# A change to a kernel

A Trainium2 kernel in raw Bass. Each change is traced through the code before it is run; then its result is given, and at the end why.

## The inputs

From the reference program:

~~~python
D_MODEL = 1024
BATCH = 1
SEQ = 1024
DEPTH = 2
DEC_BATCH = 8
DEC_SEQ = 16
PAST_LEN = 512
CHUNK = 64
Q_BLOCK = 128
N_A = DEPTH // 2
N_B = DEPTH - N_A
M_HEADS = 4
M_DK = D_MODEL // (2 * M_HEADS)
M_DV = D_MODEL // M_HEADS
M_QK = M_HEADS * M_DK
M_V = M_HEADS * M_DV
M_PROJ = 2 * M_QK + M_V + D_MODEL + 2 * M_HEADS
DA_HEADS = 8
DA_DH = D_MODEL // (2 * DA_HEADS)
DA_Q = DA_HEADS * 2 * DA_DH
FFN_HIDDEN = -(-8 * D_MODEL // (3 * 256)) * 256
N_BUCKETS = 32
MAX_DISTANCE = 128
EPS = 1e-6
kernel_name = 'yoco_mlstm_diffattn_stream_step'
_drawn_inputs = setup_inputs
def setup_inputs(seed: int = 0) -> dict:
    key = jax.random.key(seed)
    ks = jax.random.split(key, 32)
    nrm = lambda k, shape, s=1.0: jax.random.normal(k, shape, jnp.float32) * s
    D = D_MODEL
    b_gate = jnp.concatenate([nrm(ks[10], (N_A, M_HEADS), 0.1),
                              3.0 + 3.0 * jax.random.uniform(ks[11], (N_A, M_HEADS), jnp.float32)], axis=-1)
    return {
        'x_prompt': nrm(ks[0], (BATCH, SEQ, D)),
        'x_sample': nrm(ks[1], (DEC_BATCH, DEC_SEQ, D)),
        'state_C': nrm(ks[2], (N_A, DEC_BATCH, M_HEADS, M_DV, M_DK), 0.5),
        'state_n': nrm(ks[3], (N_A, DEC_BATCH, M_HEADS, M_DK)),
        'state_m': nrm(ks[4], (N_A, DEC_BATCH, M_HEADS)),
        'cache_k': nrm(ks[5], (DEC_BATCH, PAST_LEN, DA_HEADS, 2, DA_DH)),
        'cache_v': nrm(ks[6], (DEC_BATCH, PAST_LEN, DA_HEADS, 2 * DA_DH)),
        'norm_g': 1.0 + nrm(ks[7], (DEPTH, 4, D), 0.02),
        'mlstm_w_in': nrm(ks[8], (N_A, D, M_PROJ), D ** -0.5),
        'mlstm_b_gate': b_gate,
        'mlstm_g_head': 1.0 + nrm(ks[12], (N_A, M_HEADS, M_DV), 0.02),
        'mlstm_w_out': nrm(ks[13], (N_A, M_V, D), M_V ** -0.5),
        'kv_g': 1.0 + nrm(ks[14], (D,), 0.02),
        'kv_w': nrm(ks[15], (D, 2 * DA_Q), D ** -0.5),
        'rel_bias': nrm(ks[16], (N_BUCKETS, DA_HEADS), 0.5),
        'diff_w_q': nrm(ks[17], (N_B, D, DA_Q), D ** -0.5),
        'diff_lam_q1': nrm(ks[18], (N_B, DA_DH), 0.1),
        'diff_lam_k1': nrm(ks[19], (N_B, DA_DH), 0.1),
        'diff_lam_q2': nrm(ks[20], (N_B, DA_DH), 0.1),
        'diff_lam_k2': nrm(ks[21], (N_B, DA_DH), 0.1),
        'diff_g_head': 1.0 + nrm(ks[22], (N_B, 2 * DA_DH), 0.02),
        'diff_w_o': nrm(ks[23], (N_B, DA_Q, D), DA_Q ** -0.5),
        'ffn_w_in': nrm(ks[24], (DEPTH, D, 2 * FFN_HIDDEN), D ** -0.5),
        'ffn_w_out': nrm(ks[25], (DEPTH, FFN_HIDDEN, D), FFN_HIDDEN ** -0.5),
    }
def setup_inputs(seed=0):
    import zlib
    import numpy as np
    out = dict(_drawn_inputs(seed))
    spreads = {}
    factors = {'kv_g': 2.873, 'diff_g_head': 6.0}
    for name, (base, spread) in spreads.items():
        noise = np.random.default_rng([zlib.crc32(name.encode()), seed]).standard_normal(out[name].shape)
        drawn = base * np.exp(spread * noise) if base else spread * noise
        out[name] = __import__('jax').numpy.asarray(drawn.astype(out[name].dtype))
    for name, factor in factors.items():
        out[name] = (out[name] * factor).astype(out[name].dtype)
    return out
~~~

## The kernel

This version passes the check below. Parts that the changes do not touch are left out, as marked.

~~~python
from contextlib import ExitStack
import math
import numpy as np
import concourse.bass as bass
from concourse import mybir
F32 = mybir.dt.float32
F32R = mybir.dt.float32r
ALU = mybir.AluOpType
ACT = mybir.ActivationFunctionType
AX_X = mybir.AxisListType.X
P = 128
D = 1024
SEQ = 1024
NB = 8
SL = 16
PAST = 512
T = SEQ + NB * SL
NT = T // P
KT = D // P
# ... lines 20 to 22 left out
MH = 4
DK = 128
DV = 256
# ... lines 26 to 35 left out
C_ID, C_ONE, C_MP, C_MS = 0, 128, 256, 384
C_SELH = 512
C_SELL = C_SELH + MH * P
# ... lines 39 to 43 left out
C_N = C_SUM + 64
# ... lines 45 to 100 left out
def build(nc, x_prompt, x_sample, state_C, state_n, state_m, cache_k, cache_v, norm_g, mlstm_w_in,
# ... lines 102 to 105 left out
    with ctx, nc.allow_non_contiguous_dma(reason="a few gates, stabilisers and tables of rows"):
        def sem(name):
            return ctx.enter_context(nc.semaphore(name))
        base = -(-nc.sbuf_base // 32) * 32
        FB = KT * T * 4
        def at(name, off, shape, dt=F32):
            return nc.alloc_sbuf_tensor_at(name, shape, dt, offset=off)
        class Region:
            def __init__(self, lo, hi):
                self.at, self.hi = lo, hi
            def __call__(self, name, shape, dt=F32):
                n = 4 * int(np.prod(shape[1:]))
                t = at(name, self.at, shape, dt)
                self.at += -(-n // 32) * 32
                assert self.at <= self.hi, (name, self.at, self.hi)
                return t
        F0 = at("F0", base, [P, KT, T])
        F1 = at("F1", base + FB, [P, KT, T])
# ... lines 124 to 127 left out
        WRAW = [keep(f"WRAW{s}", [P, 8, P]) for s in range(2)]
        WHI = [keep(f"WHI{s}", [P, 8, P], F32R) for s in range(2)]
        WLO = [keep(f"WLO{s}", [P, 8, P], F32R) for s in range(2)]
        CST = keep("CST", [P, C_N])
# ... lines 132 to 143 left out
        RT = keep("RT", [P, NT])
        W = (keep.at, nc.sbuf_usable_end)
        r = Region(*W)
        ACC = r("ACC", [P, T])
        SQ = [r(f"SQ{i}", [P, T]) for i in range(2)]
        RQ = at("RQ", r.at, [P, TQ])
        XN = [r(f"XN{i}", [P, T]) for i in range(2)]
        r = Region(XB, XB + 2 * FB)
        ACCX = r("ACCX", [P, T])
        SQX = [r(f"SQX{i}", [P, T]) for i in range(2)]
        XT = at("XT", XB + FB, [P, NT, D])
        r = Region(*W)
        XL = [r(f"XL{i}", [P, D]) for i in range(3)]
        r = Region(*W)
        HHI = r("HHI", [P, 2, T], F32R)
        HLO = r("HLO", [P, 2, T], F32R)
        SG = r("SG", [P, NC, TC])
        HF = r("HF", [P, NC, TC])
        r = Region(*W)
        IG = r("IG", [MH, T])
        LF = r("LF", [MH, T])
        BR = r("BR", [MH, T])
        RR = r("RR", [MH, T])
        ROWS = r("ROWS", [P, T])
        NSV = r("NSV", [P, NT, P])
        M0 = r("M0", [MH, 20])
        r = Region(XB, XB + 2 * FB)
        C0N = r("C0N", [P, NB * MH, 2, DK])
        VN = [r(f"VN{i}", [P, MH, DV]) for i in range(2)]
        KN = r("KN", [P, MH, DK])
        KW = r("KW", [P, MH, DK])
        CT = r("CT", [P, MH, DV])
        CTN = r("CTN", [P, MH])
        COL = r("COL", [P, P])
        RM = r("RM", [P, MH, P])
# ... lines 179 to 185 stand in the diff
        N08 = r("N08", [NB, MH, DK])
        WS = r("WS", [P, MH, 16])
        WS8 = r("WS8", [NB, MH])
        WB = r("WB", [P, MH, NB])
# ... lines 190 to 199 stand in the diff
        KC = [r(f"KC{i}", [P, 4, 4, P]) for i in range(2)]
        VC = [r(f"VC{i}", [P, 4, 4, P]) for i in range(2)]
        r2 = Region(vp_at, vp_at + 4 * SEQ * D // P)
        KC += [r2(f"KC{i}", [P, 4, 4, P]) for i in range(2, 4)]
        VC += [r2(f"VC{i}", [P, 4, 4, P]) for i in range(2, 4)]
        r2 = Region(r.at, r.at + 4 * DH * NEAR)
        BIAS = r("BIAS", [P, DH, NEAR])
        VNW = [r2(f"VNW{i}", [SL, 4, P]) for i in range(4)]
        r = Region(W[0] + 8192, W[1])
        NSA = r("NSA", [P, NT, P])
        RAWB = r("RAWB", [P, DH, NEAR])
        VTA = r("VTA", [P, T])
        r = Region(*W)
        ST = r("ST", [P, 24, DH])
# ... lines 214 to 219 left out
        SSQ = r("SSQ", [P, 2, DH])
# ... lines 221 to 224 left out
        r = Region(*A)
        P0 = [r(f"P0{j}", [P, SEQ]) for j in range(2)]
        P1 = [r(f"P1{j}", [P, SEQ]) for j in range(2)]
        PTS = [r(f"PTS{j}", [P, SEQ // P, P]) for j in range(2)]
        W_OUT = U0["out_a"] % 2
        P0.append(at("P02", base + 4 * FB + 4096 * W_OUT, [P, SEQ]))
        BROW = [at(f"BROW{j}", base + 4 * FB + 8192 * (1 + j) + 4096 * (1 - W_OUT), [P, SEQ]) for j in range(2)]
        r = Region(*A)
        QZ = r("QZ", [P, NB, DH, 32])
# ... lines 234 to 244 left out
        PS = ctx.enter_context(nc.psum_tensor("PS", [P, 8, 512], F32))
# ... lines 246 to 251 left out
        ident = CST[:, C_ID:C_ID + P]
        ones = CST[:, C_ONE:C_ONE + P]
# ... lines 254 to 304 left out
        nt_cp = sem("nt_cp")
        nsv_sent = sem("nsv_sent")
        m_out = sem("m_out")
        sg_ready = sem("sg_ready")
        hf_ready = sem("hf_ready")
        hh_ready = sem("hh_ready")
        h_ready = sem("h_ready")
        def bc(ap, n):
            return bass.AP(ap.tensor, ap.offset, [list(x) for x in ap.ap] + [[0, n]])
        def rep(ap, n):
            a = [list(x) for x in ap.ap]
            return bass.AP(ap.tensor, ap.offset, [a[0], [0, n]] + a[1:])
        def updated(eng, n, k):
            eng.wait_ge(res_ready[k % 2], n * KT // 2 + k // 2 + 1)
# ... lines 319 to 328 stand in the diff
        l_num = sem("l_num")
        l_cup = sem("l_cup")
        l_ht = sem("l_ht")
        l_kn = sem("l_kn")
        l_col = sem("l_col")
        l_rm = sem("l_rm")
        l_e = sem("l_e")
        l_wt = sem("l_wt")
        l_kw = sem("l_kw")
        l_isb = sem("l_isb")
        l_hn = sem("l_hn")
        l_ss = sem("l_ss")
        l_rstd = sem("l_rstd")
        l_fac = sem("l_fac")
        l_sc = sem("l_sc")
        l_out = sem("l_out")
        l_ct = sem("l_ct")
        c_tr = sem("c_tr")
        c_cp = sem("c_cp")
        c_used = sem("c_used")
        c_kw = sem("c_kw")
        c_up = sem("c_up")
        c_new = sem("c_new")
        n_tr = sem("n_tr")
        n_cp = sem("n_cp")
        l_qm = sem("l_qm")
        l_wb = sem("l_wb")
        l_zero = sem("l_zero")
        pc_tr = sem("pc_tr")
        pc_cp = sem("pc_cp")
        st_out = sem("st_out")
        NSAM = NT - 1
        NBH = NB * MH
        ST_OUT = 16 * (3 + 2 * MH)
        CI, CA, CM, CW = 0, 32, 64, 96
        def heads(ap):
            return ap.rearrange("p (h t) -> p h t", h=MH)
        def mlstm_pool(pool):
            for i in range(NT):
                pool.wait_ge(l_ss, i + 1)
                pool.tensor_tensor(DEN[:, 6, :], DEN[:, 5, :], HALF[:, 0:MH], ALU.pow).then_inc(l_rstd, 1)
        def mlstm_pe(pe):
            pe.wait_ge(group_free[G0["out_m"] % 2], G0["out_m"] // 2 + 1)
            pe.wait_ge(group_free[(G0["out_m"] + 1) % 2], (G0["out_m"] + 1) // 2 + 1)
            pe.wait_ge(gate_act, 3)
# ... lines 374 to 456 stand in the diff
                    pe.wait_ge(c_cp, g - 1)
                for n in (2 * g, 2 * g + 1):
                    for v in range(2):
# ... lines 460 to 468 stand in the diff
                h = 2 * g // NB
                if 2 * g % NB == 0:
                    pe.wait_ge(l_qm, h + 1)
# ... lines 472 to 498 stand in the diff
        def mlstm_act(act):
            def load_v(i):
                act.dma_start(VN[i % 2][:, :, :], vsc[:, i, :].rearrange("p (h v) -> p h v", h=MH)).then_inc(v_landed[i % 2], 16)
            act.wait_ge(nsv_sent, 16 + 32 * UNITS["v_m"])
            act.wait_ge(group_ready, G0["out_m"])
            load_v(0)
            act.dma_start(N0R[:, :], state_n.rearrange("a b h k -> (a b h) k")).then_inc(c_landed, 16)
            act.wait_ge(c_landed, 16)
            load_v(1)
# ... lines 508 to 514 stand in the diff
            def exps(i):
                act.wait_ge(l_rm, i + 1)
                act.wait_ge(l_col, i + 1)
                for h in range(MH):
                    a = act.activation(EE[:, h, :], RM[:, h, :], ACT.Exp, bias=COL[:, CA + h:CA + h + 1], scale=-1.0)
                a.then_inc(l_e, 1)
            def state_part(i):
                act.wait_ge(l_inter, i + 1)
                for h in range(MH):
                    a = act.activation(ISB[:, h, :], PS[:, h // 2, (h % 2) * DV:(h % 2 + 1) * DV], ACT.Copy,
                                       scale=COL[:, CI + h:CI + h + 1])
                a.then_inc(l_isb, 1)
# ... lines 527 to 539 stand in the diff
                    act.wait_ge(c_tr, g + 1)
                    if g >= 2:
                        act.wait_ge(c_used, g - 1)
                    act.activation(C0T[g % 2][:, :, :], PS[:, 2 + g % 2, :].rearrange("p (b v) -> p b v", b=2),
                                   ACT.Copy).then_inc(c_cp, 1)
            keys(0)
# ... lines 546 to 568 stand in the diff
            act.wait_ge(n_cp, 3)
            act.dma_start(s_n.rearrange("a b h k -> (a b) h k"), N08[:, :, :]).then_inc(st_out, 16)
            for h in range(MH):
                act.wait_ge(c_new, NB // 2 * (h + 1))
                src = C0N[:, :, :, :].rearrange("p (b h) v k -> p b h v k", h=MH)[:, :, h]
                for v in range(2):
                    act.dma_start(s_C[0, :, h, v * P:(v + 1) * P].rearrange("b p k -> p b k"), src[:, :, v]).then_inc(st_out, 16)
            act.wait_ge(st_out, ST_OUT)
        def mlstm_dve(dve):
            dve.wait_ge(group_ready, G0["out_m"])
            dve.memset(CT[:, :, :], 0.0)
# ... lines 580 to 637 stand in the diff
                dve.tensor_tensor(DEN[:, 3, :], DEN[:, 1, :], DEN[:, 2, :], ALU.max)
                dve.drain()
                dve.tensor_tensor(DEN[:, 3, :], DEN[:, 3, :], COL[:, CM:CM + MH], ALU.max)
# ... lines 641 to 660 stand in the diff
            def gated(i):
                dve.wait_ge(l_ht, i + 1)
                for m in range(KT):
                    w = dve.scalar_tensor_tensor(F0[:, m, tile(i)], PS[:, B_NUM + m // 4, (m % 4) * P:(m % 4 + 1) * P],
                                                 GM[:, m:m + 1], F0[:, m, tile(i)], ALU.mult, ALU.mult)
                w.then_inc(l_out, 1)
# ... lines 667 to 690 stand in the diff
                    h, b = n // NB, n % NB
                    w = dve.tensor_scalar(KWB[g % 2][:, n % 2, :], KN[:, h, :], WB[:, h, b:b + 1], None, ALU.mult)
# ... lines 693 to 710 stand in the diff
            if which == "m":
                act.wait_ge(l_out, NT)
                act.wait_ge(c_new, NBH // 2)
                high(F0)
            else:
                act.wait_ge(o_done, 1)
                high(F1)
        def low_plain(dve, low, which):
            src, n = (F0, 1) if which == "m" else (F1, 5)
            if which == "m":
                dve.wait_ge(st_out, ST_OUT)
            for k in range(KT):
                low(n, k, src[:, k, :])
# ... lines 724 to 792 left out
        def tables_sp(sp):
            sp.wait_ge(x_split, 5 * KT)
            sp.wait_ge(tb_out, 16)
            sp.dma_start(RAWB[:, :, :], bass.AP(TB.tensor, 0, [[1, P], [TBL, DH], [1, NEAR]])).then_inc(at_const, 16)
# ... lines 797 to 802 left out
            for n, v in enumerate((lam_q1, lam_k1, lam_q2, lam_k2)):
                sp.dma_start(LQ[:, n, :], bass.AP(v.tensor, v.offset, [[0, P], [1, 64]])).then_inc(at_const, 16)
# ... lines 805 to 836 left out
        def attention_pool(pool):
            def bias_row_of(n):
# ... lines 839 to 841 left out
                pool.tensor_copy(BROW[n % 2][:, SEQ - NEAR:], BIAS[:, n % DH, :]).then_inc(bias_row, 1)
            def normed(i):
# ... lines 844 to 849 left out
                pool.tensor_tensor(o, o, bc(RSTD[:, i % 2, :], P), ALU.mult).then_inc(a_on, 1)
# ... lines 851 to 861 left out
        def attention_pe(pe):
# ... lines 863 to 968 left out
            def s_turn(m):
# ... lines 970 to 974 left out
                pe.transpose(PS[0:SL, 7, 0:P], PSM[:, PAST:PAST + SL], ident).then_inc(s_pt, 1)
# ... lines 976 to 1015 left out
        def attention_act(act):
# ... lines 1017 to 1022 left out
            def copies(n):
# ... lines 1024 to 1027 left out
                act.activation(PTS[n % 2][:, 0:nk, :].rearrange("p k q -> p (k q)"), PS[:, 6, 0:nk * P], ACT.Copy).then_inc(a_cp, 1)
            def copies_wide(n):
                nk = n // DH + 1
                act.wait_ge(a_ptb, wides(n))
                act.activation(PTS[n % 2][:, 4:nk, :].rearrange("p k q -> p (k q)"), PS[:, 6, 0:(nk - 4) * P], ACT.Copy).then_inc(a_cpb, 1)
            def outs(n):
# ... lines 1034 to 1038 left out
                act.activation(JNK[:, :], PS[:, 7, 0:P], ACT.Square, scale=stat(n, 8),
                               accum_out=SSQ[:, i % 2, h:h + 1])
# ... lines 1041 to 1058 left out
            def s_keys(m):
# ... lines 1060 to 1062 left out
                act.activation(KTS[:, 0:2, :], PS[:, 0:2, :], ACT.Copy).then_inc(s_kta, 1)
            s_keys(0)
            for m in range(NM):
# ... lines 1066 to 1076 left out
                act.activation(PTC[:, :, :], PS[:, 6, :].rearrange("p (t r) -> p t r", t=4), ACT.Copy).then_inc(s_pta, 1)
            act.wait_ge(s_od, NM)
            act.activation(SQS[:, :].rearrange("p (h t) -> p h t", h=DH), F1[:, :, SEQ:T], ACT.Square).then_inc(e_sq, 1)
            act.wait_ge(e_sum, 1)
            act.activation(RSS[:, :], PS[:, 0:2, :].rearrange("p b c -> p (b c)"), ACT.Ln, bias=EPSC[:, 0:1],
                           scale=1.0 / P)
            act.drain()
            act.activation(RSS[:, :], RSS[:, :], ACT.Exp, scale=-0.5).then_inc(e_rt, 1)
        def attention_dve(dve):
# ... lines 1086 to 1120 left out
            def combine(n):
# ... lines 1122 to 1131 left out
                dve.scalar_tensor_tensor(p0[:, 0:w], p1[:, 0:w], stat(n, 10), p0[:, 0:w], ALU.mult, ALU.add).then_inc(a_c, 1)
            def out_half(c):
                i, half = c // 2, c % 2
                dve.wait_ge(o_tr, c + 1)
                dve.tensor_scalar(F1[:, 4 * half:4 * half + 4, tile(i)], PS[:, 7, :].rearrange("p (k q) -> p k q", k=4), LAM[:, 7:8], None, ALU.mult).then_inc(o_cp, 1)
# ... lines 1137 to 1160 left out
            def s_scale(m):
# ... lines 1162 to 1164 left out
                dve.tensor_scalar(ON[:, :], PS[:, 7, P:2 * P], stat(m, 8), LAM[:, 6:7], ALU.mult, ALU.mult).then_inc(s_on, 1)
            def s_out(m):
                b, hg = m // 2, m % 2
                dve.wait_ge(s_ot, m + 1)
                dve.tensor_copy(F1[:, 4 * hg:4 * hg + 4, SEQ + b * SL:SEQ + (b + 1) * SL],
                                PS[:, 7, 2 * P:2 * P + 64].rearrange("p (h q) -> p h q", q=SL)).then_inc(s_od, 1)
            s_keys(0)
            for m in range(NM):
# ... lines 1173 to 1179 left out
                dve.scalar_tensor_tensor(stat(m, 4), stat(m, 0), stat(m, 2), NEG[:, 0:1], ALU.max, ALU.mult).then_inc(s_m_, 1)
# ... lines 1181 to 1190 left out
                dve.tensor_copy(PTN[:, :], PS[0:SL, 7, 0:P]).then_inc(s_ptd, 1)
# ... lines 1192 to 1220 left out
        def store_y_pe(pe):
            def turn(n):
# ... lines 1223 to 1232 left out
                dst = y_pair(kind, i)
# ... lines 1234 to 1250 left out
        def store_y_act(act):
            for i in range(3, NT):
                act.wait_ge(y_tr, y_turned("x", i))
                act.activation(XT[:, i, :], y_pair("x", i), ACT.Copy).then_inc(y_xa, 1)
            act.wait_ge(nsv_sent, VSTORED)
        def store_y_dve(dve):
# ... lines 1257 to 1260 left out
            dve.tensor_scalar(RT[:, :], PS[:, Y_E + 2, 0:NT], 1.0 / D, EPS, ALU.mult, ALU.add).then_inc(y_mean, 1)
# ... lines 1262 to 1271 left out
        def store_y_pool(pool):
            pool.wait_ge(y_mean, 1)
            pool.tensor_tensor(RT[:, :], RT[:, :], bc(HALF[:, 0], NT), ALU.pow).then_inc(y_rstd, 1)
        def store_y_sp(sp):
            for i in range(NT):
                sp.wait_ge(y_cp, i + 1)
                sp.dma_start(yp[:, i, :] if i < NT - 1 else ys, XL[i % 3][:, :]).then_inc(y_sent[i % 3], 16)
# ... lines 1279 to 1282 left out
        def _(sp):
            def const(dst, src):
                sp.dma_start(dst, src).then_inc(s_const, 16)
# ... lines 1286 to 1295 left out
            def load(par, u, src):
                sp.wait_ge(w_split, u + 1)
                dst = WRAW[par][:, :, :]
                if src.shape[1] == 2:
                    dst = dst.rearrange("p (k m) c -> p k (m c)", k=2)
                sp.dma_start(dst, src).then_inc(w_landed[par], 16)
# ... lines 1302 to 1305 left out
            def columns(name, view, col0=0):
                u0 = U0[name]
                with sp.Fori(0, UNITS[name] // 2) as i:
                    for j in range(2):
                        load((u0 + j) % 2, u0 + 2 * i + j, view[:, :, bass.ds(col0 + j * P + i * 2 * P, P)])
# ... lines 1311 to 1350 left out
        def _(pool):
# ... lines 1352 to 1386 left out
            pool.memset(F1[:, :, :], 0.0).then_inc(f1_zero, 1)
# ... lines 1388 to 1398 left out
            pool.memset(F1[:, :, :], 0.0).then_inc(f1_zero, 1)
# ... lines 1400 to 1402 left out
        def _(pe):
# ... lines 1404 to 1483 left out
            def values(name, first, split=None, vt=VT):
# ... lines 1485 to 1491 left out
                def turn_last(n, i):
                    pe.wait_ge(nt_cp, 2 * (first + n) + 2 + 2 * 2 * i)
                    pe.transpose(PS[:, 6, 0:P], vt[:, tile(NT - 1)], ident).then_inc(nt_tr, 1)
# ... lines 1495 to 1551 left out
            pe.transpose(PS[:, 7, 0:81], GROW[:, :], CST[0:81, C_ID:C_ID + 81]).then_inc(g_ready, 1)
# ... lines 1553 to 1565 left out
            pe.wait_ge(xt_act, NT)
            pe.wait_ge(xt_dve, NT)
# ... lines 1568 to 1594 left out
        def _(act):
            def squares(name, src, ready=None, sq=SQ, gain=None):
                for k in range(KT):
# ... lines 1598 to 1601 left out
                    act.activation(sq[k % 2][:, :], src[:, k, :], ACT.Square).then_inc(sq_ready, 1)
                    if gain is not None:
                        act.activation(src[:, k, :], src[:, k, :], ACT.Copy, scale=gain(k)).then_inc(y_gain, 1)
            def root(name):
                o, n = G0[name], NORMS.index(name)
                act.wait_ge(group_ready, o + 1)
                act.activation(RS[:, :].rearrange("p (c t) -> p c t", c=NC), G(o), ACT.Ln, bias=EPSC[:, 0:1],
                               scale=1.0 / D).then_inc(group_free[o % 2], 1)
                act.drain()
                act.activation(RS[:, :], RS[:, :], ACT.Exp, scale=-0.5).then_inc(rs_ready, 1)
            def evacuate_squares(name, norm):
                o0 = G0[name]
                def two(i):
                    for j in range(2):
# ... lines 1616 to 1618 left out
                        act.activation(SQ[j][:, :].rearrange("p (c t) -> p c t", c=NC), G(o0 + j), ACT.Square).then_inc(sq_ready, 1)
                        out = F1[:, bass.ds(j + 2 * i, 1), :].rearrange("p a (c t) -> p (a c) t", c=NC)
                        act.activation(out, G(o0 + j), ACT.Copy).then_inc(group_free[(o0 + j) % 2], 1)
# ... lines 1622 to 1624 left out
            def pre_root(name):
# ... lines 1626 to 1629 left out
                act.activation(RQ[:, :], RQ[:, :], ACT.Exp, scale=-0.5).then_inc(pre_rt, 1)
                for half in range(2):
                    act.wait_ge(pre_bc, 2 * n + half + 1)
                    act.activation(RS[:, 2 * TQ * half:2 * TQ * (half + 1)].rearrange("p (b t) -> p b t", b=2), PS[:, 6:8, 0:TQ],
                                   ACT.Copy).then_inc(pre_cp, 1)
                act.drain().then_inc(rs_ready, 1)
            def high_gain(gain):
                for k in range(KT):
                    act.activation(XHI[:, k, :], F0[:, k, :], ACT.Copy, scale=gain(k)).then_inc(x_hi, 1)
            def high_squares(name, gain):
                for k in range(KT):
                    updated(act, PRES.index(name), k)
                    act.activation(XHI[:, k, :], F0[:, k, :], ACT.Copy, scale=gain(k)).then_inc(x_hi, 1)
                    if squares_used(name, k - 2) > 0:
                        act.wait_ge(sq_used, squares_used(name, k - 2))
                    act.activation(SQ[k % 2][:, :], F0[:, k, :], ACT.Square).then_inc(sq_ready, 1)
            def high(src):
                for k in range(KT):
                    act.activation(XHI[:, k, :], src[:, k, :], ACT.Copy).then_inc(x_hi, 1)
            def evacuate(name, dst, fn=ACT.Copy, scale=1.0):
                o0, n = G0[name], GROUPS[name]
                with act.Fori(0, n // 2) as i:
                    for j in range(2):
                        act.wait_ge(group_ready, o0 + j + 1 + 2 * i)
                        out = dst[:, bass.ds(j + 2 * i, 1), :].rearrange("p a (c t) -> p (a c) t", c=NC)
                        act.activation(out, G(o0 + j), fn, scale=scale).then_inc(group_free[(o0 + j) % 2], 1)
            def values(name, buf, dst_p, dst_s, first, evacuated=False):
                o0 = G0[name]
                with act.Fori(0, GROUPS[name] // 2) as i:
                    for j in range(2):
# ... lines 1660 to 1665 left out
                        act.activation(buf[:, 0:NT - 1, :].rearrange("p t m -> p (t m)"),
                                       PS[:, 6:8, :].rearrange("p b c -> p (b c)"), ACT.Copy).then_inc(nt_cp, 1)
                        act.wait_ge(nt_tr, 2 * (first + j) + 2 + 4 * i)
                        act.activation(buf[:, NT - 1, :], PS[:, 6, 0:P], ACT.Copy).then_inc(nt_cp, 1)
                        act.wait_ge(nt_cp, 2 * (first + j) + 3 + 4 * i)
                        col = bass.ds(j * P + i * 2 * P, P)
                        act.dma_start(dst_p[:, :, col], buf[:, 0:NT - 1, :]).then_inc(nsv_sent, 16)
                        act.dma_start(dst_s[:, col], buf[:, NT - 1, :]).then_inc(nsv_sent, 16)
            def ffn(name):
# ... lines 1675 to 1679 left out
                def hidden(t, n):
                    act.wait_ge(hf_ready, n + 1)
                    act.activation(HHI[:, t, :].rearrange("p (c t) -> p c t", c=NC), HF[:, :, :], ACT.Copy).then_inc(hh_ready, 1)
# ... lines 1683 to 1698 left out
            for i in range(NT):
# ... lines 1700 to 1703 left out
                act.activation(F0[:, 0:4, tile(i)], PS[:, 2 * (i % 4), :].rearrange("p (k t) -> p k t", k=4),
                               ACT.Copy).then_inc(xt_act, 1)
# ... lines 1706 to 1983 left out
~~~

## The check

Each version is built for the chip and then run in the instruction-level simulator with its race detector on. The run must end, and the outputs must be finite and agree with the reference within bounds. A version can fail by a data race, a semaphore race, a deadlock, NaN or inf, wrong values, a read of memory that it has not written, or a refusal by the build. The simulator fills memory that was never written with NaN and refuses most reads of bytes that still belong to an earlier tile.

## Change 1, to the kernel above

~~~diff
--- before.py
+++ after.py
@@ -179,7 +179,7 @@
         EE = r("EE", [P, MH, P])
         WT = r("WT", [P, MH, P])
         ISB = r("ISB", [P, MH, DV])
-        HN = r("HN", [P, MH, DV])
+        HN = [r(f"HN{i}", [P, MH, DV]) for i in range(2)]
         JUNK = r("JUNK", [P, DV])
         N0R = r("N0R", [NB * MH, DK])
         N0T = r("N0T", [P, NB * MH])
@@ -190,10 +190,10 @@
         QN = r("QN", [P, MH, NB])
         DEN = r("DEN", [P, 8, MH])
         PNR = r("PNR", [MH, DK])
-        r = Region(W[0], W[0] + 2 * 4 * T)
+        r = Region(W[0], W[0] + 3 * 4 * T)
         QM = r("QM", [P, NB, P])
         C0T = [r(f"C0T{i}", [P, 2, DV]) for i in range(2)]
-        KWB = [QM[:, 2 * i:2 * i + 2, :] for i in range(2)]
+        KWB = [r(f"KWB{i}", [P, 2, P]) for i in range(2)]
         r = Region(XB, XB + 2 * FB)
         vp_at = r.at
         VP = r("VP", [P, SEQ // P, D])
@@ -319,10 +319,16 @@
         FFN_L = {"ffn0": 0, "ffn1": 1}
         def tile(i):
             return slice(i * P, (i + 1) * P)
-        B_KN, B_COL, B_R, B_S, B_NUM, B_DEN, B_N = 0, 1, 2, 3, 4, 6, 7
+        B_KN, B_R, B_S, B_NUM, B_SMALL = 6, 2, 3, 4, 7
+        X_N, X_COL, X_CTN = 64, 128, 256
+        LAG = 5
         v_landed = [sem(f"v_landed{i}") for i in range(2)]
         c_landed = sem("c_landed")
+        l_ws = sem("l_ws")
         l_tr = sem("l_tr")
+        l_ctr = sem("l_ctr")
+        l_den = sem("l_den")
+        l_n = sem("l_n")
         l_rbc = sem("l_rbc")
         l_st = sem("l_st")
         l_inter = sem("l_inter")
@@ -374,83 +380,102 @@
             pe.wait_ge(gate_dve, 3)
             for h in range(MH):
                 sel = CST[0:MH, C_SELH + h * P:C_SELH + (h + 1) * P]
-                pe.matmul(PS[:, B_N, 16 * h:16 * h + 8], sel, ROWS[0:MH, P - 1:SEQ:P], start=True, stop=True)
-                mm = pe.matmul(PS[:, B_N, 16 * h + 8:16 * h + 16], sel, ROWS[0:MH, SEQ + SL - 1:T:SL], start=True, stop=True)
-            mm.then_inc(l_tr, 1)
-            pe.wait_ge(c_landed, 16)
-            pe.transpose(PS[:, B_DEN, 0:NBH], N0R[:, :], CST[0:NBH, C_ID:C_ID + NBH]).then_inc(n_tr, 1)
+                pe.matmul(PS[:, B_SMALL, 16 * h:16 * h + 8], sel, ROWS[0:MH, P - 1:SEQ:P], start=True, stop=True)
+                mm = pe.matmul(PS[:, B_SMALL, 16 * h + 8:16 * h + 16], sel, ROWS[0:MH, SEQ + SL - 1:T:SL], start=True, stop=True)
+            mm.then_inc(l_ws, 1)
             def q(h, i):
                 return F1[:, h, tile(i)]
             def k(h, i):
                 return F1[:, MH + h, tile(i)]
-            def turns(i):
+            def turn_keys(i):
                 if i:
-                    pe.wait_ge(l_isb, i)
+                    pe.wait_ge(l_kn, i)
                 for h in range(MH):
-                    pe.transpose(PS[:, B_KN, h * P:(h + 1) * P], k(h, i), ident)
-                pe.transpose(PS[:, B_COL, 0:P], ROWS[:, tile(i)], ident).then_inc(l_tr, 1)
+                    mm = pe.transpose(PS[:, B_KN, h * P:(h + 1) * P], k(h, i), ident)
+                mm.then_inc(l_tr, 1)
+            def turn_rows(i):
+                if i:
+                    pe.wait_ge(l_den, i)
+                else:
+                    pe.wait_ge(n_cp, 1)
+                pe.transpose(PS[:, B_SMALL, X_COL:X_COL + P], ROWS[:, tile(i)], ident).then_inc(l_ctr, 1)
             def scores(i):
                 if i:
-                    pe.wait_ge(l_ct, i)
+                    pe.wait_ge(l_rm, i)
                 for h in range(MH):
                     mm = pe.matmul(PS[:, B_R, h * P:(h + 1) * P], CST[0:MH, C_SELH + h * P:C_SELH + (h + 1) * P],
                                    RR[:, tile(i)], start=True, stop=True)
                 mm.then_inc(l_rbc, 1)
+                if i:
+                    pe.wait_ge(l_wt, i)
                 for h in range(MH):
                     mm = pe.matmul(PS[:, B_S, h * P:(h + 1) * P], k(h, i), q(h, i), start=True, stop=True)
                 mm.then_inc(l_st, 1)
+            def inter(i):
+                pe.wait_ge(l_col, i + 1)
+                if i:
+                    pe.wait_ge(l_ct, i)
+                else:
+                    pe.wait_ge(l_zero, 1)
+                for h in range(MH):
+                    pe.matmul(PS[:, h // 2, (h % 2) * DV:(h % 2 + 1) * DV], q(h, i), CT[:, h, :], start=True, stop=True)
+                    mm = pe.matmul(PS[:, B_SMALL, 4 + h:5 + h], q(h, i), CTN[:, h:h + 1], start=True, stop=True)
+                mm.then_inc(l_inter, 1)
             def intra(i):
                 pe.wait_ge(l_wt, i + 1)
                 pe.wait_ge(v_landed[i % 2], 16 * (i // 2 + 1))
-                if i:
-                    pe.wait_ge(l_out, i)
-                else:
+                if i == 0:
                     pe.wait_ge(n_cp, 2)
+                if i >= 2:
+                    pe.wait_ge(l_out, i - 1)
                 for h in range(MH):
                     pe.matmul(PS[:, B_NUM + h // 2, (h % 2) * DV:(h % 2 + 1) * DV], WT[:, h, :], VN[i % 2][:, h, :],
                               start=True, stop=True)
-                    mm = pe.matmul(PS[:, B_DEN, h:h + 1], WT[:, h, :], ones[:, 0:1], start=True, stop=True)
-                return mm
+                    mm = pe.matmul(PS[:, B_SMALL, h:h + 1], WT[:, h, :], ones[:, 0:1], start=True, stop=True)
+                mm.then_inc(l_num, 1)
+            def key_sums(i):
+                pe.wait_ge(l_kw, i + 1)
+                for h in range(MH):
+                    mm = pe.matmul(PS[:, B_SMALL, X_N + h:X_N + h + 1], KW[:, h, :], ones[:, 0:1], start=True, stop=True)
+                mm.then_inc(l_n, 1)
+            def state_sums(i):
+                pe.wait_ge(l_isb, i + 1)
+                for h in range(MH):
+                    mm = pe.matmul(PS[:, h // 2, (h % 2) * DV:(h % 2 + 1) * DV], KW[:, h, :], VN[i % 2][:, h, :],
+                                   start=True, stop=True)
+                mm.then_inc(l_cup, 1)
             def outputs(i):
+                pe.wait_ge(l_hn, min(i + 2, NT))
                 pe.wait_ge(l_sc, i + 1)
                 for m in range(KT):
-                    mm = pe.transpose(PS[:, B_NUM + m // 4, (m % 4) * P:(m % 4 + 1) * P], HN[:, m // 2, (m % 2) * P:(m % 2 + 1) * P], ident)
+                    mm = pe.transpose(PS[:, B_NUM + m // 4, (m % 4) * P:(m % 4 + 1) * P], HN[i % 2][:, m // 2, (m % 2) * P:(m % 2 + 1) * P], ident)
                 mm.then_inc(l_ht, 1)
-            turns(0)
+            turn_keys(0)
+            turn_rows(0)
             scores(0)
+            pe.wait_ge(c_landed, 16)
+            pe.transpose(PS[:, B_NUM + 1, 0:NBH], N0R[:, :], CST[0:NBH, C_ID:C_ID + NBH]).then_inc(n_tr, 1)
             for i in range(NSAM):
-                pe.wait_ge(l_kn, i + 1)
-                pe.wait_ge(l_col, i + 1)
-                if i == 0:
-                    pe.wait_ge(l_zero, 1)
-                    pe.wait_ge(n_cp, 2)
-                else:
-                    pe.wait_ge(l_hn, i)
-                for h in range(MH):
-                    pe.matmul(PS[:, h // 2, (h % 2) * DV:(h % 2 + 1) * DV], q(h, i), CT[:, h, :], start=True, stop=True)
-                    mm = pe.matmul(PS[:, B_DEN, 4 + h:5 + h], q(h, i), CTN[:, h:h + 1], start=True, stop=True)
-                mm.then_inc(l_inter, 1)
-                intra(i).then_inc(l_num, 1)
-                pe.wait_ge(l_kw, i + 1)
-                for h in range(MH):
-                    pe.matmul(PS[:, 2 + h // 2, (h % 2) * DV:(h % 2 + 1) * DV], KW[:, h, :], VN[i % 2][:, h, :],
-                              start=True, stop=True)
-                    mm = pe.matmul(PS[:, B_N, h:h + 1], KW[:, h, :], ones[:, 0:1], start=True, stop=True)
-                mm.then_inc(l_cup, 1)
-                turns(i + 1)
+                inter(i)
+                intra(i)
+                turn_keys(i + 1)
+                turn_rows(i + 1)
+                key_sums(i)
+                state_sums(i)
+                if i:
+                    outputs(i - 1)
                 scores(i + 1)
-                outputs(i)
-            pe.wait_ge(l_out, NSAM)
+            i = NSAM
+            pe.wait_ge(l_ct, i)
             for j in range(2):
                 for h in range(2):
                     for v in range(2):
-                        pe.transpose(PS[:, 4 + j, (2 * h + v) * P:(2 * h + v + 1) * P], CT[:, 2 * j + h, v * P:(v + 1) * P], ident)
-            pe.transpose(PS[0:MH, B_DEN, 256:256 + P], CTN[:, :], ident).then_inc(pc_tr, 1)
-            i = NSAM
-            pe.wait_ge(pc_cp, 1)
-            intra(i).then_inc(l_num, 1)
-            pe.wait_ge(l_kn, i + 1)
-            pe.wait_ge(l_col, i + 1)
+                        pe.transpose(PS[:, j, (2 * h + v) * P:(2 * h + v + 1) * P], CT[:, 2 * j + h, v * P:(v + 1) * P], ident)
+            pe.transpose(PS[0:MH, B_SMALL, X_CTN:X_CTN + P], CTN[:, :], ident).then_inc(pc_tr, 1)
+            pe.wait_ge(l_sc, i)
+            for m in range(KT):
+                mm = pe.transpose(PS[:, B_NUM + m // 4, (m % 4) * P:(m % 4 + 1) * P], HN[1][:, m // 2, (m % 2) * P:(m % 2 + 1) * P], ident)
+            mm.then_inc(l_ht, 1)
             pe.wait_ge(c_landed, 48)
             def turn_states(g):
                 if g >= 2:
@@ -460,9 +485,25 @@
                         mm = pe.transpose(PS[:, 2 + g % 2, (n % 2) * DV + v * P:(n % 2) * DV + (v + 1) * P],
                                           C0N[:, n % NB * MH + n // NB, v, :], ident)
                 mm.then_inc(c_tr, 1)
+            def state_updates(g):
+                pe.wait_ge(c_kw, g + 1)
+                if g:
+                    pe.wait_ge(c_new, g)
+                for n in (2 * g, 2 * g + 1):
+                    for v in range(2):
+                        h = n // NB
+                        mm = pe.matmul(PS[:, B_KN, (n % 2) * DV + v * DK:(n % 2) * DV + (v + 1) * DK],
+                                       VN[i % 2][:, h, v * P:(v + 1) * P], KWB[g % 2][:, n % 2, :], start=True, stop=True)
+                mm.then_inc(c_up, 1)
+            pe.wait_ge(l_wt, i + 1)
+            turn_states(0)
+            pe.wait_ge(pc_cp, 1)
+            pe.wait_ge(l_out, i)
+            intra(i)
+            pe.wait_ge(l_kn, i + 1)
+            pe.wait_ge(l_col, i + 1)
             for h in range(MH):
-                pe.matmul(PS[:, B_DEN, 16 + NB * h:16 + NB * (h + 1)], q(h, i), N0T[:, h:NBH:MH], start=True, stop=True)
-            turn_states(0)
+                pe.matmul(PS[:, B_SMALL, 16 + NB * h:16 + NB * (h + 1)], q(h, i), N0T[:, h:NBH:MH], start=True, stop=True)
             for g in range(NBH // 2):
                 if g + 1 < NBH // 2:
                     turn_states(g + 1)
@@ -472,27 +513,20 @@
                 pe.wait_ge(c_cp, g + 1)
                 for b in (2 * g % NB, 2 * g % NB + 1):
                     mm = pe.matmul(PS[:, h // 2, (h % 2) * DV:(h % 2 + 1) * DV], QM[:, b, :], C0T[g % 2][:, b % 2, :],
-                              start=b == 0, stop=b == NB - 1)
+                                   start=b == 0, stop=b == NB - 1)
                 mm.then_inc(c_used, 1)
-            pe.transpose(PS[:, B_N, 128:256], ident, ident).then_inc(l_inter, 1)
+                if g >= LAG:
+                    state_updates(g - LAG)
+            pe.transpose(PS[:, B_SMALL, X_COL:X_COL + P], ident, ident).then_inc(l_inter, 1)
+            for g in range(NBH // 2 - LAG, NBH // 2):
+                state_updates(g)
             pe.wait_ge(l_wb, 1)
             pe.wait_ge(l_hn, i + 1)
             pe.wait_ge(l_isb, i + 1)
             for h in range(MH):
                 pe.matmul(PS[0:NB, 0, h * DK:(h + 1) * DK], WB[:, h, :], KN[:, h, :], start=True, stop=True)
-            pe.matmul(PS[0:NB, B_DEN, 0:MH], CST[:, C_SELL:C_SELL + NB], COL[:, CI:CI + MH], start=True, stop=True).then_inc(n_tr, 1)
-            for g in range(NBH // 2):
-                if g == NBH // 4:
-                    outputs(i)
-                pe.wait_ge(c_kw, g + 1)
-                if g >= 2:
-                    pe.wait_ge(c_new, g - 1)
-                for n in (2 * g, 2 * g + 1):
-                    for v in range(2):
-                        h = n // NB
-                        mm = pe.matmul(PS[:, 2 + g % 2, (n % 2) * DV + v * DK:(n % 2) * DV + (v + 1) * DK],
-                                       VN[i % 2][:, h, v * P:(v + 1) * P], KWB[g % 2][:, n % 2, :], start=True, stop=True)
-                mm.then_inc(c_up, 1)
+            pe.matmul(PS[0:NB, B_SMALL, 0:MH], CST[:, C_SELL:C_SELL + NB], COL[:, CI:CI + MH], start=True, stop=True).then_inc(n_tr, 1)
+            outputs(i)
             pe.wait_ge(c_new, NBH // 2)
             pe.wait_ge(l_out, NT)
             pe.wait_ge(n_cp, 3)
@@ -508,7 +542,7 @@
             act.dma_start(N08[:, :, :], state_n.rearrange("a b h k -> (a b) h k")).then_inc(c_landed, 16)
             act.dma_start(C0N[:, :, :, :], state_C.rearrange("a b h (v p) k -> p (a b h) v k", p=P)).then_inc(c_landed, 16)
             def keys(i):
-                act.wait_ge(l_tr, i + 2)
+                act.wait_ge(l_tr, i + 1)
                 if i:
                     act.wait_ge(l_kw, i)
                 act.activation(KN[:, :, :], heads(PS[:, B_KN, :]), ACT.Copy).then_inc(l_kn, 1)
@@ -527,13 +561,13 @@
             def sums(i):
                 act.wait_ge(l_hn, i + 1)
                 for h in range(MH):
-                    act.activation(JUNK[:, :], HN[:, h, :], ACT.Square, scale=DEN[:, 4, h:h + 1], accum_out=DEN[:, 7, h:h + 1])
+                    act.activation(JUNK[:, :], HN[i % 2][:, h, :], ACT.Square, scale=DEN[:, 4, h:h + 1], accum_out=DEN[:, 7, h:h + 1])
                     act.drain()
                 act.activation(DEN[:, 5, :], DEN[:, 7, :], ACT.Identity, bias=EPSC[:, 0:1], scale=1.0 / DV).then_inc(l_ss, 1)
             def scaled(i):
                 act.wait_ge(l_fac, i + 1)
                 for h in range(MH):
-                    a = act.activation(HN[:, h, :], HN[:, h, :], ACT.Copy, scale=DEN[:, 7, h:h + 1])
+                    a = act.activation(HN[i % 2][:, h, :], HN[i % 2][:, h, :], ACT.Copy, scale=DEN[:, 7, h:h + 1])
                 a.then_inc(l_sc, 1)
             def sample_states():
                 for g in range(NBH // 2):
@@ -546,23 +580,23 @@
             exps(0)
             for i in range(NSAM):
                 state_part(i)
+                keys(i + 1)
                 sums(i)
-                keys(i + 1)
-                scaled(i)
                 if i + 2 < NT:
                     act.wait_ge(l_cup, i + 1)
                     load_v(i + 2)
                 exps(i + 1)
+                scaled(i)
             act.wait_ge(pc_tr, 1)
             for j in range(2):
-                act.activation(ISB[:, 2 * j:2 * j + 2, :].rearrange("p h (v k) -> p (h v k)", v=2), PS[:, 4 + j, :], ACT.Copy)
-            act.activation(PNR[:, :], PS[0:MH, B_DEN, 256:256 + P], ACT.Copy).then_inc(pc_cp, 1)
+                act.activation(ISB[:, 2 * j:2 * j + 2, :].rearrange("p h (v k) -> p (h v k)", v=2), PS[:, j, :], ACT.Copy)
+            act.activation(PNR[:, :], PS[0:MH, B_SMALL, X_CTN:X_CTN + P], ACT.Copy).then_inc(pc_cp, 1)
             act.wait_ge(pc_cp, 1)
             act.dma_start(p_C.rearrange("a b h (v p) k -> p (a b h) v k", p=P),
                           ISB[:, :, :].rearrange("p h (v k) -> p h v k", v=2)).then_inc(st_out, 16)
             act.dma_start(p_n.rearrange("a b h k -> (a b h) k"), PNR[:, :]).then_inc(st_out, 16)
+            sample_states()
             act.wait_ge(st_out, 32)
-            sample_states()
             state_part(NSAM)
             sums(NSAM)
             scaled(NSAM)
@@ -580,58 +614,57 @@
             dve.memset(CTN[:, :], 0.0).then_inc(l_zero, 1)
             dve.wait_ge(gate_act, 3)
             dve.memset(QM[:, :, :], 0.0)
-            dve.wait_ge(l_tr, 1)
-            dve.tensor_copy(WS[:, :, :].rearrange("p h c -> p (h c)"), PS[:, B_N, 0:64]).then_inc(n_cp, 1)
-            dve.wait_ge(n_tr, 1)
-            dve.tensor_copy(N0T[:, :], PS[:, B_DEN, 0:NBH]).then_inc(n_cp, 1)
+            dve.wait_ge(l_ws, 1)
+            dve.tensor_copy(WS[:, :, :].rearrange("p h c -> p (h c)"), PS[:, B_SMALL, 0:64]).then_inc(n_cp, 1)
             def columns(i):
-                dve.wait_ge(l_tr, i + 2)
+                dve.wait_ge(l_ctr, i + 1)
                 if i:
+                    dve.wait_ge(l_n, i)
                     dve.wait_ge(l_isb, i)
                 dve.drain()
-                dve.tensor_copy(COL[:, :], PS[:, B_COL, 0:P]).then_inc(l_col, 1)
+                dve.tensor_copy(COL[:, :], PS[:, B_SMALL, X_COL:X_COL + P]).then_inc(l_col, 1)
             def maxima(i):
                 dve.wait_ge(l_rbc, i + 1)
                 mask = CST[:, C_MS:C_MS + P] if i == NSAM else CST[:, C_MP:C_MP + P]
                 dve.tensor_tensor(RM[:, :, :], heads(PS[:, B_R, :]), rep(mask, MH), ALU.add).then_inc(l_rm, 1)
                 dve.drain()
             def weights(i):
-                dve.wait_ge(l_kn, i + 1)
+                dve.wait_ge(l_st, i + 1)
+                dve.wait_ge(l_e, i + 1)
+                if i:
+                    dve.wait_ge(l_num, i)
+                dve.tensor_tensor(WT[:, :, :], heads(PS[:, B_S, :]), EE[:, :, :], ALU.mult).then_inc(l_wt, 1)
+            def weighted_keys(i):
                 if i == NSAM:
                     for h in range(MH):
                         w = dve.tensor_scalar(WB[:, h, :], CST[:, C_BM:C_BM + NB], COL[:, CW + h:CW + h + 1], None, ALU.mult)
                     w.then_inc(l_wb, 1)
                 else:
+                    dve.wait_ge(l_kn, i + 1)
                     if i:
                         dve.wait_ge(l_cup, i)
                     for h in range(MH):
                         w = dve.tensor_scalar(KW[:, h, :], KN[:, h, :], COL[:, CW + h:CW + h + 1], None, ALU.mult)
                     w.then_inc(l_kw, 1)
-                dve.wait_ge(l_st, i + 1)
-                dve.wait_ge(l_e, i + 1)
-                if i:
-                    dve.wait_ge(l_num, i)
-                dve.tensor_tensor(WT[:, :, :], heads(PS[:, B_S, :]), EE[:, :, :], ALU.mult).then_inc(l_wt, 1)
-            def masked_queries():
-                for h in range(MH):
-                    if h:
-                        dve.wait_ge(c_used, NB // 2 * h)
-                    dst = bass.AP(QM[:, :, :].tensor, QM[:, :, :].offset, [list(QM[:, :, :].ap[0]), [P + SL, NB], [1, SL]])
-                    dve.tensor_copy(dst, F1[:, h, SEQ:T].rearrange("p (b t) -> p b t", t=SL)).then_inc(l_qm, 1)
+            def masked_queries(h):
+                if h:
+                    dve.wait_ge(c_used, NB // 2 * h)
+                dst = bass.AP(QM[:, :, :].tensor, QM[:, :, :].offset, [list(QM[:, :, :].ap[0]), [P + SL, NB], [1, SL]])
+                dve.tensor_copy(dst, F1[:, h, SEQ:T].rearrange("p (b t) -> p b t", t=SL)).then_inc(l_qm, 1)
             def quotients(i):
                 dve.wait_ge(l_inter, i + 1)
                 dve.wait_ge(l_num, i + 1)
                 if i == NSAM:
-                    dve.tensor_tensor(QN[:, :, :], PS[:, B_DEN, 16:16 + NBH].rearrange("p (h b) -> p h b", h=MH),
+                    dve.tensor_tensor(QN[:, :, :], PS[:, B_SMALL, 16:16 + NBH].rearrange("p (h b) -> p h b", h=MH),
                                       rep(CST[:, C_BM:C_BM + NB], MH), ALU.mult)
                     dve.drain()
                     dve.tensor_reduce(DEN[:, 1, :], QN[:, :, :], AX_X, ALU.add)
                     dve.drain()
                     dve.tensor_tensor(DEN[:, 0, :], DEN[:, 1, :], COL[:, CI:CI + MH], ALU.mult)
                 else:
-                    dve.tensor_tensor(DEN[:, 0, :], PS[:, B_DEN, 4:8], COL[:, CI:CI + MH], ALU.mult)
+                    dve.tensor_tensor(DEN[:, 0, :], PS[:, B_SMALL, 4:8], COL[:, CI:CI + MH], ALU.mult)
                 dve.drain()
-                dve.tensor_tensor(DEN[:, 1, :], PS[:, B_DEN, 0:4], DEN[:, 0, :], ALU.add)
+                dve.tensor_tensor(DEN[:, 1, :], PS[:, B_SMALL, 0:4], DEN[:, 0, :], ALU.add).then_inc(l_den, 1)
                 dve.drain()
                 dve.tensor_scalar(DEN[:, 2, :], DEN[:, 1, :], -1.0, None, ALU.mult)
                 dve.drain()
@@ -641,20 +674,20 @@
                 dve.drain()
                 dve.reciprocal(DEN[:, 4, :], DEN[:, 3, :])
                 dve.wait_ge(l_isb, i + 1)
-                if i:
-                    dve.wait_ge(l_ht, i)
+                if i >= 2:
+                    dve.wait_ge(l_ht, i - 1)
                 for j in range(2):
-                    dve.tensor_tensor(HN[:, 2 * j:2 * j + 2, :], PS[:, B_NUM + j, :].rearrange("p (h v) -> p h v", h=2),
+                    dve.tensor_tensor(HN[i % 2][:, 2 * j:2 * j + 2, :], PS[:, B_NUM + j, :].rearrange("p (h v) -> p h v", h=2),
                                       ISB[:, 2 * j:2 * j + 2, :], ALU.add)
                 dve.drain().then_inc(l_hn, 1)
             def new_state(i):
                 dve.wait_ge(l_cup, i + 1)
                 for h in range(MH):
                     dve.scalar_tensor_tensor(CT[:, h, :], CT[:, h, :], WS[:, h, i:i + 1],
-                                             PS[:, 2 + h // 2, (h % 2) * DV:(h % 2 + 1) * DV], ALU.mult, ALU.add)
+                                             PS[:, h // 2, (h % 2) * DV:(h % 2 + 1) * DV], ALU.mult, ALU.add)
                 dve.tensor_tensor(CTN[:, :], CTN[:, :], WS[:, :, i], ALU.mult)
                 dve.drain()
-                dve.tensor_tensor(CTN[:, :], CTN[:, :], PS[:, B_N, 0:MH], ALU.add).then_inc(l_ct, 1)
+                dve.tensor_tensor(CTN[:, :], CTN[:, :], PS[:, B_SMALL, X_N:X_N + MH], ALU.add).then_inc(l_ct, 1)
             def factors(i):
                 dve.wait_ge(l_rstd, i + 1)
                 dve.tensor_tensor(DEN[:, 7, :], DEN[:, 4, :], DEN[:, 6, :], ALU.mult).then_inc(l_fac, 1)
@@ -667,24 +700,21 @@
             columns(0)
             maxima(0)
             weights(0)
+            weighted_keys(0)
+            dve.wait_ge(n_tr, 1)
+            dve.tensor_copy(N0T[:, :], PS[:, B_NUM + 1, 0:NBH]).then_inc(n_cp, 1)
             for i in range(NSAM):
                 quotients(i)
+                columns(i + 1)
                 new_state(i)
-                columns(i + 1)
+                maxima(i + 1)
+                if i:
+                    gated(i - 1)
                 factors(i)
-                maxima(i + 1)
                 weights(i + 1)
-                gated(i)
-            masked_queries()
-            quotients(NSAM)
-            dve.wait_ge(n_tr, 2)
-            dve.tensor_copy(WS8[:, :], PS[0:NB, B_DEN, 0:MH])
-            dve.drain()
-            for h in range(MH):
-                dve.scalar_tensor_tensor(N08[:, h, :], N08[:, h, :], WS8[:, h:h + 1], PS[0:NB, 0, h * DK:(h + 1) * DK],
-                                         ALU.mult, ALU.add)
-            dve.drain().then_inc(n_cp, 1)
-            for g in range(NBH // 2):
+                weighted_keys(i + 1)
+            gated(NSAM - 1)
+            def sample_keys(g):
                 if g >= 2:
                     dve.wait_ge(c_up, g - 1)
                 for n in (2 * g, 2 * g + 1):
@@ -693,18 +723,32 @@
                 w.then_inc(c_kw, 1)
                 if g:
                     update(dve, g - 1)
-                if g == 4:
-                    factors(NSAM)
-                if g == NBH // 4 + 1:
-                    gated(NSAM)
+            dve.wait_ge(l_kn, NT)
+            for g in range(NBH // 2):
+                if 2 * g % NB == 0:
+                    masked_queries(2 * g // NB)
+                if g >= LAG:
+                    sample_keys(g - LAG)
+            quotients(NSAM)
+            for g in range(NBH // 2 - LAG, NBH // 2):
+                sample_keys(g)
             update(dve, NBH // 2 - 1)
+            dve.wait_ge(n_tr, 2)
+            dve.tensor_copy(WS8[:, :], PS[0:NB, B_SMALL, 0:MH])
+            dve.drain()
+            for h in range(MH):
+                dve.scalar_tensor_tensor(N08[:, h, :], N08[:, h, :], WS8[:, h:h + 1], PS[0:NB, 0, h * DK:(h + 1) * DK],
+                                         ALU.mult, ALU.add)
+            dve.drain().then_inc(n_cp, 1)
+            factors(NSAM)
+            gated(NSAM)
             dve.drain()
         def update(dve, g):
             dve.wait_ge(c_up, g + 1)
             for n in (2 * g, 2 * g + 1):
                 h, b = n // NB, n % NB
                 c0 = C0N[:, b * MH + h, :, :].rearrange("p v k -> p (v k)")
-                w = dve.scalar_tensor_tensor(c0, c0, WS[:, h, 8 + b:9 + b], PS[:, 2 + g % 2, (n % 2) * DV:(n % 2 + 1) * DV],
+                w = dve.scalar_tensor_tensor(c0, c0, WS[:, h, 8 + b:9 + b], PS[:, B_KN, (n % 2) * DV:(n % 2 + 1) * DV],
                                              ALU.mult, ALU.add)
             w.then_inc(c_new, 1)
         def high_plain(act, high, which):
~~~

### Trace

Step 1. Hunks in order.
- `HN` becomes two buffers of [P, MH, DV] in the XB region.
- The W[0] region grows from 2·4·T to 3·4·T bytes, and `KWB` gets its own bytes instead of slices of `QM`.
- Banks are renamed: keys in 6, R in 2, S in 3, numerators in 4 and 5, and small results (`B_SMALL`) in 7 at columns 0, 64, 128 and 256. New semaphores are `l_ws`, `l_ctr`, `l_den`, `l_n`.
- PE: the recurrence is split into `inter`, `intra`, `key_sums` and `state_sums`, with `outputs(i - 1)` one trip late. The sample updates trail by LAG = 5 in bank 6.
- ACT: `keys(i + 1)` comes before `sums(i)`, `scaled(i)` after `exps(i + 1)`, and `sample_states` before the wait for 32.
- DVE: same split; `masked_queries(h)` and `sample_keys(g)` are interleaved, and the N08 work moves to the end.

Step 2. Does the XB region still fit 2·FB = 73728 bytes? C0N 32768, VN 8192, KN 2048, KW 2048, CT 4096, CTN 32, COL 512: 49696. RM, EE, WT at 2048 each: 55840. ISB 4096, HN 8192: 68128. JUNK 1024, N0R 512, N0T 128, N08 2048: 71840. WS 256, WS8 32, WB 128, QN 128, DEN 128, PNR 512: 73024. It fits by 704.

Step 3. W[0]: QM 4096, C0T 4096, KWB 2048 make 10240 of 13824. KWB covers 8192 to 10240, the end of LF and the first 1024 bytes of BR. RR begins at 13824, so the live `RR[:, tile(i)]` is untouched. BR's readers stand in left-out lines; KWB is first written in the sample tail, after `gate_act` 3 and the whole recurrence. Nothing printed reads BR that late.

Step 4. Bank 7 is the riskiest sharing, since the Trainium skill's PSUM page makes two engines on one bank and quadrant an error. Prologue: PE writes 0..63 and incs `l_ws`; DVE copies WS, `n_cp` = 1; `turn_rows(0)` waits `n_cp` 1; `inter(0)` waits `l_col` 1. Trip i: `inter` and `intra` write 0..7, `l_num` = i+1; DVE's last read of them carries `l_den`, and `turn_rows(i + 1)` has `pe.wait_ge(l_den, i)` with its own argument, so i+1. `key_sums(i)` follows, and `columns(i + 1)` has `dve.wait_ge(l_n, i)`, again i+1, so it reads after both writes. `new_state(i)` reads X_N and incs `l_ct`; `inter(i + 1)` waits for it. Every alternation is fenced.

Step 5. Bank 7 in the tail: the CTN transpose follows `l_ct` 8, which is after `columns(8)` on DVE. ACT copies it to PNR and incs `pc_cp`; `intra(8)` comes after `pc_cp` 1. N0T products are written before `l_inter` 9, and `quotients(8)` waits for that. WS8's matmul waits `l_hn` 9, past all those reads, and DVE reads it after `n_tr` 2.

Step 6. Banks 4 and 5. N0R's transpose uses bank 5, read under `n_tr` 1, and `intra(0)` waits `n_cp` 2. `intra(1)` waits `l_wt` 2, which DVE raises after `quotients(0)` drained. `outputs(0)` waits `l_hn` 2 and `l_sc` 1; `gated(0)` raises `l_out` 1; `intra(2)` waits `l_out` 1. Last: `outputs(7)` waits only `l_sc` 8. Could `gated(6)` still be reading? `scaled(7)` needs `l_fac` 8, from `factors(7)`, queued on DVE behind `gated(6)`; the Trainium skill calls that queue strict FIFO, and increments fire on completion. HN[1] there is 7 % 2.

Step 7. Banks 0 and 1: `state_sums(i)` waits `l_isb` i+1, `inter(i + 1)` waits `l_ct` i+1, the CT transposes wait `l_ct` 8, and the QM products come after `pc_cp` 1. Each head's accumulation ends before the next `start` clears the bank's bits, and data stays. Banks 2 and 3: `scores` waits `l_rm` and `l_wt`; `turn_states(0)` waits `l_wt` 9, later than `maxima(8)`. Bank 6: `turn_keys(i)` waits `l_kn` i; updates begin after `l_kn` 9 and wait `c_new` g.

Step 8. SBUF reuse. HN[0] at i = 2 waits `l_ht` 1; at i = 8, `l_ht` 7, which is `outputs(6)`. DEN row 4 is rewritten by `quotients(i + 1)` after `factors(i)`, which required `l_rstd`, hence `sums(i)` finished. DEN row 7 is refilled by ACT in `sums(i + 1)`, which waits `l_hn` i+2; DVE raises that after its wait for `l_isb` i+2, which ACT raises behind `scaled(i)`. COL is overwritten after `l_isb` i+1, later than `exps(i)`, with DVE's own readers drained. ISB(i+1) needs `l_inter`, past `l_col` and thus past HN(i). KW and VN wait `l_cup`.

Step 9. Can the main loop lock? Trip 1: DVE passes `quotients(1)` and `columns(2)`; PE runs `turn_rows(2)`, `key_sums(1)`, `state_sums(1)`, then `outputs(0)` needing `l_sc` 1, finished by ACT at the end of its trip 0 from `factors(0)`. `scores(2)` frees `maxima(2)`, then `gated(0)`, `factors(1)`. ACT waits in `exps(2)` for `l_rm` 3 and then `scaled(1)`; no cycle. Trip 7 is alike, and `keys(8)` needs `l_kw` 8, the eighth and last increment.

Step 10. Sample tail. DVE g = 4 waits `c_used` 4; g = 5 gives `c_kw` 1; PE at g = 5 does update 0. At g = 6 DVE gives `c_kw` 2 and waits `c_up` 1, present. At g = 8 it waits `c_used` 8, raised by PE at g = 7 ahead of `state_updates(2)`. At g = 15 PE needs `c_kw` 11 and `c_new` 10, both from `sample_keys(10)`. Then `l_inter` 9 is raised before update 11; DVE's `quotients(8)` needs `l_isb` 9, and ACT is past `sample_states`. Updates 11 to 15 run; PE raises `n_tr` 2 before `outputs(8)`, whose `l_sc` 9 follows `factors(8)`. All move.

Step 11. WB is written in `weighted_keys(8)` and read in `sample_keys(0)`, with the drains of `quotients` no longer between. Is it a same-engine stale read? `masked_queries(1)` waits `c_used` 4, which PE raises only after `l_qm` 1, from a DVE instruction behind the WB write. So the order passes through a semaphore. C0N's load reaches DVE through PE's wait for 48 and `c_up`.

Step 12. Counts: `n_cp` 3, `l_ht` 9, `l_out` 9, `c_new` 16, `st_out` 11·16 = ST_OUT. Formulas and indices keep their values; the wait for 32 still precedes the new ISB write. DVE's `low_plain` waits for all stores.

Step 13. No fault was found. The riskiest access is the shared bank 7, closed by `l_den`, `l_n` and `l_ct`; what is left is BR under KWB and some of bank 6's earlier users, in unseen lines. The forecast is a pass.

Verdict before the run: it passes the check (chance of passing: 84 in 100).

### Result

The version passed the check. It also gave the right result on a Trainium2 chip.

## Why change 1 passed

A near version failed with a data race:

~~~text
PsumBankConflict: PSUM bank conflict (core 0): DVE READ(PS) and the earlier PE WRITE(PS) both use PSUM bank 2, partitions 0-31, and nothing orders them: the earlier instruction is PE instruction #2010 and engine DVE is only synchronized with PE instructions through #2006.
Prior Instruction I-2751 :  PE Matmult out=[dt.float32@PS_set+1408:[[4096, 128], [1, 128]]] in=[dt.float32@RR_88_set+128:[[1152, 4], [1, 128]], dt.float32@CST_59_set+896:[[1362, 4], [1, 128]]] start_tensor_calc=True stop_tensor_calc=True tile_size=(32, 128) tile_position=(0, 0)  update:S[l_rbc]++1
[cut]
~~~

From that version to this one:

~~~diff
--- before.py
+++ after.py
@@ -685,5 +685,5 @@
                 for h in range(MH):
                     dve.scalar_tensor_tensor(CT[:, h, :], CT[:, h, :], WS[:, h, i:i + 1],
-                                             PS[:, 2 + h // 2, (h % 2) * DV:(h % 2 + 1) * DV], ALU.mult, ALU.add)
+                                             PS[:, h // 2, (h % 2) * DV:(h % 2 + 1) * DV], ALU.mult, ALU.add)
                 dve.tensor_tensor(CTN[:, :], CTN[:, :], WS[:, :, i], ALU.mult)
                 dve.drain()
~~~

Several PSUM banks got new users here, and three places must agree on each. State sums moved to banks 0 and 1. `state_sums` writes `PS[:, h // 2, ...]` behind `pe.wait_ge(l_isb, i + 1)`, `new_state` reads `PS[:, h // 2, ...]` behind `dve.wait_ge(l_cup, i + 1)`, and `inter(i + 1)` rewrites those banks only after `l_ct`. So every handover is fenced.

The near version left the reader at `PS[:, 2 + h // 2, ...]`. Banks 2 and 3 now belong to `scores`, which PE issues after `state_sums` with no wait on `new_state`. The message fits: output offset 1408 is bank 2, column 384, the h = 3 matmul; `RR_88_set+128` is tile 1, so this is `scores(1)`, whose last row matmul updates `l_rbc`. The DVE reader is likely `new_state(0)`, the line that differs. DVE was synchronised through PE #2006; four matmuls later is #2010, which fits `l_cup` on the last of `state_sums(0)`.

The deciding rule is in the message and the Trainium skill's PSUM page: two engines on one bank and quadrant need an order. The near version would also have taken wrong data as state sums; its values were not run to a comparison. The passing version gave the right result on the chip too.

The trace in hindsight. The forecast was right. Step 7 decided it: `state_sums` behind `l_isb`, `inter(i + 1)` behind `l_ct`. It did not quote `new_state`'s bank index, the very line on which the near version broke, and step 13 ranked bank 7 as the riskiest sharing instead. The totals hold when recounted: 73024 of 73728 bytes, 10240 of 13824, and 11·16 for `ST_OUT`. Steps 3 and 13 left BR's readers and some of bank 6's earlier users to left-out lines; the pass shows no conflict there in the simulated run, and the chip gave right values.

To carry over. When a change renumbers PSUM banks, list for each bank every writer and every reader on all engines and compare the index expressions themselves: a correct semaphore wait does not protect a reader that still names the old bank.
